# Three-layer modulated transformer: two attentions, a conformer block, gated feed-forwards

A Trainium2 kernel in raw Bass, and a series of changes to it. Each change is traced through the code, then its result is given.

The kernel runs six sub-layers in a row: attention at `s` 0 and 2, a conformer block at 4 and gated feed-forwards at 1, 3 and 5, each between a pre-norm and a post-norm. Weights arrive by DMA in eight rotating units, and the scalar and vector engines split fp32 operands into high and low parts so that the tensor engine can form each weight product from three matmuls per block. PSUM holds `Y`, four banks for the output rows, and `work`, four banks for intermediate products; `mix` is an SBUF area whose columns are reused by each sub-layer. Pool computes the reciprocal norms, initialises `acc` and loads gains. The engines run separate instruction streams, and all order between them comes from counting semaphores such as `alo`, `v_ev`, `pT_ev` and `y0_done`.

## The inputs

The reference program's inputs, by name, type and shape:

~~~text
x: float32 [1, 256, 1024]
c: float32 [1, 1024]
rel_bias: float32 [32, 8]
ada_w: float32 [2, 1024, 6144]
ada_b: float32 [2, 6144]
norm_g: float32 [2, 4, 1024]
moba_w_qkv: float32 [1, 1024, 3072]
moba_w_o: float32 [1, 1024, 1024]
diff_w_qkv: float32 [1, 1024, 3072]
diff_w_o: float32 [1, 1024, 1024]
diff_lambda: float32 [1, 4, 64]
diff_subln_g: float32 [1, 128]
ffn_w_in: float32 [2, 1024, 5632]
ffn_w_out: float32 [2, 2816, 1024]
c_2: float32 [1, 1024]
mod_w_2: float32 [1, 1024, 6144]
mod_b_2: float32 [1, 6144]
norm_pre_mix_2: float32 [1, 1024]
norm_post_mix_2: float32 [1, 1024]
norm_pre_ffn_2: float32 [1, 1024]
norm_post_ffn_2: float32 [1, 1024]
a_pw1_w_2: float32 [1, 1024, 2048]
a_pw1_b_2: float32 [1, 2048]
a_dw_w_2: float32 [1, 31, 1024]
a_dw_b_2: float32 [1, 1024]
a_ln_g_2: float32 [1, 1024]
a_ln_b_2: float32 [1, 1024]
a_pw2_w_2: float32 [1, 1024, 1024]
a_pw2_b_2: float32 [1, 1024]
b_group_w_2: float32 [0, 4, 256, 256]
b_group_b_2: float32 [0, 1024]
b_scale_2: float32 [0, 1024]
c_in_w_2: float32 [0, 1024, 3072]
c_conv_w_2: float32 [0, 3, 1024]
c_out_w_2: float32 [0, 1024, 1024]
f_up_w_2: float32 [1, 1024, 5632]
f_dw_w_2: float32 [1, 3, 5632]
f_dw_b_2: float32 [1, 5632]
f_down_w_2: float32 [1, 2816, 1024]
~~~

## The kernel

This version passes the check below. Parts that the changes do not touch are left out, as marked.

~~~python
from contextlib import ExitStack
import concourse.bass as bass
from concourse import mybir
F32 = mybir.dt.float32
F32R = mybir.dt.float32r
ALU = mybir.AluOpType
ACT = mybir.ActivationFunctionType
AX = mybir.AxisListType
P = 128
S = 256
D = 1024
H = 8
KT = D // P
TT = S // P
FT = 22
FF = FT * P
CONV = 31
NP = 13
EPS, LN_EPS = 1e-6, 1e-5
LAMBDA_INIT = 0.8 - 0.6 * 0.7408182206817179
REL = 384
BLK = 512
NBLK = 6 * D // BLK
PADW = S + CONV - 1
LAST = 5
NORM, PW1B, DWB, LNG, LNB, SUB = 0, 48, 64, 72, 80, 88
FDW, ADW = 89, 89 + 8 * FT
COLS = ADW + CONV * KT
PAR_ROWS = (16, 89, 4 * FT, 4 * FT, 16 * KT, 15 * KT)
USE = {0: (0, 0, 0, 0), 1: (4, 4, 4, 4), 2: (15, 15, 15, 4), 3: (19, 19, 19, 8),
       4: (30, 30, 30, 8), 5: (34, 34, 32, 10)}
ROWS = {0: 0, 1: 8, 2: 30, 3: 38, 5: 60}
STEPS = {1: 0, 3: 22, 4: 44, 5: 52}
HEADS = {0: 0, 2: 8}
NI_A, NI_F, NI_C = H // 2, FT // 2, KT // 2
def build(nc, x, c, rel_bias, ada_w, ada_b, norm_g, moba_w_qkv, moba_w_o, diff_w_qkv, diff_w_o,
# ... lines 37 to 40 left out
    with ExitStack() as ctx:
        def sb(name, shape, dt=F32):
            return ctx.enter_context(nc.sbuf_tensor(name, shape, dt))
        def sem(name):
            return ctx.enter_context(nc.semaphore(name))
        rel_rows = nc.dram_tensor("rel_rows", (H, P, REL), F32, kind="Internal").ap()
# ... lines 47 to 70 left out
        Y = ctx.enter_context(nc.psum_tensor("Y", [P, 4, 512], F32))
        work = ctx.enter_context(nc.psum_tensor("work", [P, 4, 512], F32))
# ... lines 73 to 77 left out
        pT = mix[:, 1792:2176]
        oraw = mix[:, 2176:2432]
        osc = mix[:, 2432:2688]
        lam_in, lam_pr = oraw, osc[:, 0:128]
        yG = mix[:, 0:TT * D].rearrange("p (t n) -> p t n", t=TT)
        gate_of = {n: mix[:, at:at + 2 * S].rearrange("p (j n) -> p j n", j=2)
                   for n, at in ((1, 0), (3, 0), (5, 0), (4, 2176))}
        act32 = mix[:, 512:512 + 2 * S].rearrange("p (j n) -> p j n", j=2)
        upad = mix[:, 0:2 * PADW].rearrange("p (j n) -> p j n", j=2)
        cacc = mix[:, 576:576 + 2 * S].rearrange("p (j n) -> p j n", j=2)
        b2row = mix[0:1, 1152:1152 + D]
        ln_mean = mix[:, 0:S]
        ln_diag = mix[:, 576:576 + S].rearrange("p (t n) -> p t n", t=TT)
        convT = head_bias[:, :, 0:S]
        tap_hi = head_bias[:, :, S:S + CONV]
        tap_lo = head_bias[:, :, S + 32:S + 32 + CONV]
        tap_parts = head_bias[:, :, S:S + 64].rearrange("p t (w c) -> p t w c", w=2)[:, :, :, 0:NP]
        part = xs[:, :, 576:576 + S]
        diag = [w[:, 6:8, :].rearrange("p u (m n) -> p (u m) n", n=P) for w in (whi, wlo)]
        prow = xs[:, 0, 0:6 * P].rearrange("p (g n) -> p g n", g=6)
        onehot = xs[0:32, 1, 0:REL]
        relrow = xs[0:H, 1, REL:2 * REL]
        par_bank = [Y[:, 3, :], work[:, 0, :], work[:, 1, :], work[:, 2, :], Y[:, 1, :], Y[:, 2, :]]
        ssx, msx, rsx = small[:, 0:2], small[:, 2:4], small[:, 4:6]
        ssy, msy, rsy = small[:, 6:8], small[:, 8:10], small[:, 10:12]
        mhalf, eps2 = small[:, 12:13], small[:, 13:14]
        mmax, mneg = small[:, 14:18], small[:, 18:22]
        msum, mrec = small[:, 22:26], small[:, 26:30]
        lrec = small[:, 30:32]
        sso, mso, rso = small[:, 32:34], small[:, 34:36], small[:, 36:38]
        subg = small[:, 38:39]
        lamv, lame, lamf = small[:, 40:42], small[:, 42:44], small[:, 44:46]
        lneps, ln_ms, ln_rs = small[:, 48:49], small[:, 50:52], small[:, 52:54]
        ld = [sem(f"unit_loaded{u}") for u in range(8)]
        hi = [sem(f"unit_hi{u}") for u in range(8)]
        lo = [sem(f"unit_lo{u}") for u in range(8)]
        used = [sem(f"unit_multiplied{u}") for u in range(8)]
        ada_ld = [sem(f"ada_loaded{k}") for k in range(4)]
        gemv = sem("gemv_steps")
        acc_zero, acc_bias = sem("acc_zero"), sem("acc_bias")
        c_loaded, par_loaded, x_loaded = sem("c_loaded"), sem("par_loaded"), sem("x_loaded")
        rel_loaded, rel_mm, rel_row = sem("rel_loaded"), sem("rel_mm"), sem("rel_row")
# ... lines 120 to 151 left out
        block = ctx.enter_context(nc.Block())
        def need(eng, s, v):
            if not (isinstance(v, int) and v <= 0):
                eng.wait_ge(s, v)
# ... lines 156 to 173 left out
        def _(sp):
            def load(u, n, src):
# ... lines 176 to 178 left out
                if len(src.shape) == 3:
                    dst = dst.rearrange("p (k n) -> p k n", k=KT)
                sp.dma_start(dst, src).then_inc(ld[u], 16)
            def col_unit(w, at):
                return w[:, bass.ds(at, P)].rearrange("(k p) n -> p k n", p=P)
            def row_unit(w, at):
                return w[bass.ds(at, P), :]
# ... lines 186 to 272 left out
            for t in range(TT):
                sp.wait_ge(x_ready, 2 * LAST + t + 1)
                sp.dma_start(out[0, t * P:(t + 1) * P, :], xt[:, t, :]).then_inc(stored, 16)
            sp.wait_ge(stored, 16 * TT)
        @block.gpsimd
        def _(pool):
            pool.memset(ident[:], 0.0).then_inc(id_zero, 1)
            pool.wait_ge(id_zero, 1)
            pool.affine_select(out=ident[:], in_=ident[:], compare_op=ALU.not_equal, fill=1.0, base=0,
                               pattern=[[-1, P]], channel_multiplier=1).then_inc(consts, 1)
            pool.memset(ones[:], 1.0).then_inc(consts, 1)
            pool.memset(mhalf, -0.5).then_inc(consts, 1)
            pool.memset(eps2, 2 * EPS).then_inc(consts, 1)
            pool.memset(lneps, LN_EPS).then_inc(consts, 1)
            def row(src):
                return bass.AP(src.tensor, src.offset, [[0, P], [1, D]])
            def acc_init(layer):
                if layer:
                    pool.wait_ge(mod_gf, layer)
                pool.memset(acc[:], 0.0).then_inc(acc_zero, 1)
                pool.wait_ge(acc_zero, layer + 1)
                bias = ada_b[layer:layer + 1, :] if layer < 2 else mod_b_2[0:1, :]
                pool.dma_start(acc[0:1, :], bias).then_inc(acc_bias, 16)
            def gains(layer):
                need(pool, x_ready, 4 * layer)
                post = ((norm_g[layer, 1], norm_g[layer, 3]) if layer < 2
                        else (norm_post_mix_2[0], norm_post_ffn_2[0]))
                for g, src in zip((Ga, Gf), post):
                    pool.dma_start(g[:], row(src)).then_inc(gain_loaded, 16)
                if layer == 2:
                    pool.dma_start(b2row, a_pw2_b_2[0:1, :]).then_inc(b2_loaded, 16)
            def rstd(ss, ms, rs, ss_done, ms_done, rs_done, at, t):
                pool.wait_ge(ss_done, at + 1)
                pool.tensor_scalar(ms[:, t:t + 1], ss[:, t:t + 1], EPS, None, ALU.add).then_inc(ms_done, 1)
                pool.wait_ge(ms_done, at + 1)
                pool.tensor_tensor(rs[:, t:t + 1], ms[:, t:t + 1], mhalf, ALU.pow).then_inc(rs_done, 1)
            acc_init(0)
            pool.wait_ge(consts, 5)
            for s in range(LAST + 1):
                for t in range(TT):
                    rstd(ssx, msx, rsx, ssx_done, msx_done, rsx_done, 2 * s + t, t)
                if s % 2 == 0:
                    gains(s // 2)
                elif s < 5:
                    acc_init(s // 2 + 1)
                if s == 2:
                    def head_rstd(i):
                        for at in range(2 * TT):
                            t = at % TT
                            pool.wait_ge(oss, i * 4 + at + 1)
                            pool.tensor_tensor(mso[:, t:t + 1], sso[:, t:t + 1], eps2, ALU.add).then_inc(oms, 1)
                            pool.wait_ge(oms, i * 4 + at + 1)
                            pool.tensor_tensor(rso[:, t:t + 1], mso[:, t:t + 1], mhalf, ALU.pow)\
                                .then_inc(ors, 1)
                    with pool.Fori(0, NI_A) as i:
                        head_rstd(i)
                if s == 4:
                    pool.wait_ge(lms_done, 1)
                    pool.tensor_tensor(ln_rs, ln_ms, mhalf.broadcast_to([P, TT]), ALU.pow).then_inc(lrs_done, 1)
                for t in range(TT):
                    rstd(ssy, msy, rsy, ssy_done, msy_done, rsy_done, 2 * s + t, t)
        @block.tensor
        def _(pe):
            def col_product(dst, u, n, early=None):
                pe.wait_ge(lo[u], n + 1)
                for k in range(KT):
                    if early is not None and k % 2 == 0:
                        pe.wait_ge(hlo, 4 * early + k // 2 + 1)
                    ws = slice(k * P, (k + 1) * P)
                    for m, (w, h) in enumerate(((whi, h_hi), (whi, h_lo), (wlo, h_hi))):
                        mm = pe.matmul(dst, w[:, u, ws], h[:, k, :], start=(k == 0 and m == 0),
                                       stop=(k == KT - 1 and m == 2))
                mm.then_inc(used[u], 1)
            def row_product(a_h, a_l, u, n, first=False, end=False):
                pe.wait_ge(lo[u], n + 1)
                for t in range(TT):
                    ts = slice(t * P, (t + 1) * P)
                    for m, (a, w) in enumerate(((a_h, whi), (a_h, wlo), (a_l, whi))):
# ... lines 351 to 353 left out
                    if t == 0 and end:
                        mm.then_inc(y0_done, 1)
                mm.then_inc(used[u], 1)
            def mod_columns(base):
                for m in range(2 * KT):
# ... lines 359 to 369 left out
            def mod_gate_a(layer):
                pe.wait_ge(gemv, 8 * (NBLK * layer + 6))
                mod_gate(2 * D, mod_ga)
            def mod_rest(layer):
                pe.wait_ge(gemv, 8 * NBLK * (layer + 1))
                mod_columns(3 * D)
                pe.wait_ge(mod_ga_used, layer + 1)
                mod_gate(5 * D, mod_gf)
            def pre_norm(s):
# ... lines 379 to 382 left out
                for t in range(TT):
                    pe.wait_ge(xs_ready, 2 * s + t + 1)
                    for k in range(KT):
                        at = (k % 2) * S + t * P
                        mm = pe.transpose(work[:, k // 2, at:at + P], xs[:, t, k * P:(k + 1) * P], ident[:])
                        if t == TT - 1 and k % 2:
                            mm.then_inc(hT, 1)
            pe.wait_ge(consts, 5)
            for g, rows in enumerate(PAR_ROWS):
                if g == 0:
                    pe.wait_ge(c_loaded, 32)
                elif g == 1:
                    pe.wait_ge(par_loaded, 16 * 16)
                pe.transpose(par_bank[g][:, 0:rows], prow[0:rows, g, :],
                             ident[0:rows, 0:rows]).then_inc(par_T, 1)
            pe.wait_ge(rel_loaded, 48)
            pe.matmul(Y[0:H, 0, 0:REL], relt[:], onehot, start=True, stop=True).then_inc(rel_mm, 1)
            def attention(s):
                hb, rb, nb, nb3 = HEADS[s], ROWS[s], USE[s][0], USE[s][3]
                def head_out_T(T, n):
                    pe.wait_ge(osn, (T - hb) * 2 + 2)
                    pe.wait_ge(v_ev, n)
                    for t in range(TT):
                        mm = pe.transpose(work[:, 1, S + t * P:S + (t + 1) * P], osc[:, t * P:(t + 1) * P], ident[:])
                    mm.then_inc(oT_mm, 1)
                def probs_T(T, more=True):
                    pe.wait_ge(p_done, T * 2 + 2)
                    pe.wait_ge(qk_ev, (T + 2 if more else T + 1))
                    for m in range(3):
                        mm = pe.transpose(work[:, 0, m * P:(m + 1) * P], pr[:, 0, m * P:(m + 1) * P], ident[:])
                    mm.then_inc(pT_mm, 1)
                def head_values(i, j):
                    pe.wait_ge(pT_ev, i * 2 + (hb + j + 1))
                    pe.wait_ge(v_ev, i + (hb // 2 + 1))
                    need(pe, alo, i * 2 + (rb + j))
                    v0, v1 = (vv[:, t, j * P:(j + 1) * P] for t in range(TT))
                    if s == 0:
                        pe.matmul(work[:, 1, 0:P], v0, pT[:, 0:P], start=True, stop=True)
                        pe.matmul(work[:, 1, P:S], v0, pT[:, P:S], start=True, stop=False)
                        mm = pe.matmul(work[:, 1, P:S], v1, pT[:, S:3 * P], start=False, stop=True)
                    else:
                        pe.matmul(work[:, 1, 0:P], pT[:, 0:P], v0, start=True, stop=True)
                        pe.matmul(work[:, 1, P:S], pT[:, P:S], v0, start=True, stop=False)
                        mm = pe.matmul(work[:, 1, P:S], pT[:, S:3 * P], v1, start=False, stop=True)
                    mm.then_inc(pv_mm, 1)
                def scores(T):
                    pe.wait_ge(qk_ev, T + 1)
                    if s == 0:
                        need(pe, sb_done, T)
                        pe.matmul(work[:, 2, 0:P], qk[:, 0:P], qk[:, S:S + P], start=True, stop=True)
                        mm = pe.matmul(work[:, 2, P:3 * P], qk[:, P:S], qk[:, S:2 * S], start=True, stop=True)
                    else:
                        need(pe, sb_done, (T - hb) * 2 + HEADS[2])
                        for g in range(2):
                            half = slice(g * 64, (g + 1) * 64)
                            pe.matmul(work[:, 2 + g, 0:P], qk[half, 0:P], qk[half, S:S + P],
                                      start=True, stop=True)
                            mm = pe.matmul(work[:, 2 + g, P:3 * P], qk[half, P:S], qk[half, S:2 * S],
                                           start=True, stop=True)
                    mm.then_inc(s_mm, 1)
                def values(T, n):
# ... lines 444 to 449 left out
                    for t, units in ((0, (4, 6)), (1, (4, 5)), (1, (5, 6))):
# ... lines 451 to 453 left out
                        for k in range(KT):
                            ws = slice(k * P, (k + 1) * P)
                            for m, (h, w) in enumerate(((h_hi, whi), (h_lo, whi), (h_hi, wlo))):
                                mm = pe.matmul(dst, h[:, k, ts], w[:, u0:u1, ws],
                                               start=(k == 0 and m == 0), stop=(k == KT - 1 and m == 2))
                        if t:
                            mm.then_inc(used[u0], 1)
                def w_o(i, j, first=False, end=False):
                    pe.wait_ge(alo, i * 2 + (rb + j + 1))
                    row_product(a_hi[:, j, :], a_lo[:, j, :], 6 + j, i + nb3, first, end)
                def step(i, j):
                    T = i * 2 + (hb + j)
                    start = isinstance(i, int) and i == 0
                    need(pe, pT_ev, T - 1)
                    col_product(work[:, 0, 0:S], j, i + nb, s if start and j == 0 else None)
                    col_product(work[:, 0, S:2 * S], 2 + j, i + nb)
                    if s == 2 and not start:
                        head_out_T(T - 2, i + (hb // 2 + j))
                    if not (start and j == 0):
                        probs_T(T - 1)
                    scores(T)
                    if j:
                        head_values(i, 0)
                    elif not start:
                        head_values(i - 1, 1)
                    if not start:
                        w_o(i - 1, j, first=isinstance(i, int) and i == 1 and j == 0)
                    if j == 0:
                        values(T, i + nb)
                for i in range(2):
                    step(i, 0)
                    step(i, 1)
                with pe.Fori(2, NI_A) as i:
                    step(i, 0)
                    step(i, 1)
                T = hb + H
                if s == 2:
                    head_out_T(T - 2, T // 2)
                probs_T(T - 1, more=False)
                pe.wait_ge(sb_done, H if s == 0 else 2 * H + HEADS[2])
                mod_gate_a(s // 2)
                head_values(NI_A - 1, 1)
                w_o(NI_A - 1, 0)
                if s == 0:
                    pe.wait_ge(pT_ev, T)
                    mod_rest(s // 2)
                else:
                    pe.wait_ge(pT_ev, T)
                    mod_rest(s // 2)
                    head_out_T(T - 1, T // 2)
                w_o(NI_A - 1, 1, end=True)
            def gated(s):
                rb, fb, nb, nb2 = ROWS[s], STEPS[s], USE[s][0], USE[s][2]
                def down(i, j, first=False, end=False):
                    pe.wait_ge(alo, i * 2 + (rb + j + 1))
                    row_product(a_hi[:, j, :], a_lo[:, j, :], 4 + j, i + nb2, first, end)
                def step(i, j):
                    start = isinstance(i, int) and i == 0
                    before = i * 2 + j - 1
                    if not start:
                        if s == 5:
                            pe.wait_ge(cv_g, before)
                        else:
                            pe.wait_ge(gate_done, before + fb)
                    col_product(work[:, 2 * j, 0:S], j, i + nb, s if start and j == 0 else None)
                    if not start:
                        if s == 5:
                            pe.wait_ge(cv_u, before)
                        else:
                            pe.wait_ge(act_done, before + fb)
                    col_product(work[:, 2 * j + 1, 0:S], 2 + j, i + nb)
                    if j == 1:
                        down(i, 0, first=start)
                    elif not start:
                        down(i - 1, 1)
                def both(i, more):
                    step(i, 0)
                    step(i, 1)
                sweep(pe, 1, NI_F, s, both)
                if s < LAST:
                    pe.wait_ge(act_done, fb + FT - 1)
                    mod_first(s // 2 + 1)
                down(NI_F - 1, 1, end=True)
            def conformer():
                nb, fb = USE[4][0], STEPS[4]
                def conv(i, j):
                    T = i * 2 + j
# ... lines 541 to 554 left out
                def step(i, j):
                    start = isinstance(i, int) and i == 0
                    before = i * 2 + (j - 1 + fb)
                    if not start:
                        pe.wait_ge(act_done, before)
                    col_product(work[:, 2 * j, 0:S], j, i + nb, 4 if start and j == 0 else None)
                    if not start:
                        pe.wait_ge(gate_done, before)
                    col_product(work[:, 2 * j + 1, 0:S], 2 + j, i + nb)
                    if not start:
                        mean_sum(i * 2 + (j - 2), first=isinstance(i, int) and i == 1 and j == 0)
                    if j:
                        conv(i, 0)
                    elif not start:
                        conv(i - 1, 1)
# ... lines 570 to 584 left out
                mod_gate_a(2)
                pe.wait_ge(ln_dg, TT)
                for t in range(TT):
                    mm = pe.matmul(work[:, 1, t * P:(t + 1) * P], ones[:], ln_diag[:, t, :], start=True, stop=True)
# ... lines 589 to 612 left out
        def _(act):
            def prep(u, n):
                act.wait_ge(ld[u], n * 16 + 16)
                need(act, used[u], n)
                act.activation(whi[:, u, :], raw[:, u, :], ACT.Copy).then_inc(hi[u], 1)
            def params(dst, src, s):
                act.dma_start(dst, src).then_inc(s, 16)
            def rows(src):
                return src.rearrange("a (r p) -> (a r) p", p=P)
# ... lines 622 to 645 left out
            act.wait_ge(rel_row, 1)
            act.dma_start(rel_rows, relrow.unsqueeze(1).broadcast_to([H, P, REL])).then_inc(rel_stored, 16)
            for u in range(4, 6):
                prep(u, 0)
# ... lines 650 to 653 left out
            def pre_norm(s):
# ... lines 655 to 679 left out
                high(3)
            def post_norm(s, u, n):
                for t in range(TT):
                    if t == 0:
                        act.wait_ge(y0_done, s + 1)
                    else:
                        act.wait_ge(used[u], n + 1)
                    act.activation(xs[:, t, :], Y[:, 2 * t:2 * t + 2, :].rearrange("p a b -> p (a b)"),
                                   ACT.Square, scale=D ** -0.5,
                                   accum_out=ssy[:, t:t + 1]).then_inc(ssy_done, 1)
            def attention(s):
                hb, rb, nb, nb3 = HEADS[s], ROWS[s], USE[s][0], USE[s][3]
                ne = 2 if s == 0 else 4
                def probs_T(T):
                    act.wait_ge(pT_mm, T + 1)
                    need(act, pv_mm, T)
                    act.activation(pT, work[:, 0, 0:3 * P], ACT.Copy).then_inc(pT_ev, 1)
                def out_hi(i, j):
                    if s == 0:
                        act.wait_ge(pv_mm, i * 2 + (hb + j + 1))
                        src, by = work[:, 1, 0:S], 1.0
                    else:
# ... lines 702 to 705 left out
                def squares(T):
                    act.wait_ge(ocp, T - hb + 1)
                    for t in range(TT):
                        need(act, oT_mm, T - hb)
                        act.activation(osc[:, t * P:(t + 1) * P], oraw[:, t * P:(t + 1) * P], ACT.Square,
                                       scale=0.125, accum_out=sso[:, t:t + 1]).then_inc(oss, 1)
                def step(i, j, more):
                    T = i * 2 + (hb + j)
                    start = isinstance(i, int) and i == 0
                    first = start and j == 0
                    act.wait_ge(used[2 + j], i + (nb + 1))
                    need(act, s_mm, T)
                    act.activation(qk, work[:, 0, :], ACT.Copy).then_inc(qk_ev, 1)
                    if s == 2 and not start:
                        out_hi(i - 1, j)
                    if not first:
                        probs_T(T - 1)
                    if more:
                        prep(j, i + (nb + 1))
                        prep(2 + j, i + (nb + 1))
                    act.wait_ge(ng_done, T + 1)
                    for q, (a, b) in enumerate(((0, P), (P, 3 * P))):
                        for g in range(ne // 2):
                            m = q * (ne // 2) + g
                            act.activation(pr[:, g, a:b], pr[:, g, a:b], ACT.Exp, bias=mneg[:, m:m + 1],
                                           accum_out=msum[:, m:m + 1]).then_inc(ex_done, 1)
                    if not first:
                        if s == 2:
                            squares(T - 1)
                        elif j:
                            out_hi(i, 0)
                        else:
                            out_hi(i - 1, 1)
                    prep(6 + j, i + nb3)
                    if j == 0:
                        act.wait_ge(used[5], i + (nb + 1))
                        need(act, pv_mm, T)
                        act.activation(mix[:, 512:1024], work[:, 1, :], ACT.Copy).then_inc(v_ev, 1)
                    if more:
                        prep(4 + j, i + (nb + 1))
# ... lines 746 to 753 left out
                T = hb + H
# ... lines 755 to 760 left out
            def gated(s):
                rb, fb, nb, nb2 = ROWS[s], STEPS[s], USE[s][0], USE[s][2]
                gate = gate_of[s]
                def step(i, j, more):
                    start = isinstance(i, int) and i == 0
                    F = i * 2 + (fb + j)
                    if not start:
                        prep(4 + j, i + nb2)
                    act.wait_ge(used[j], i + (nb + 1))
                    if not start:
                        act.wait_ge(act_done, F - 1)
                    if s == 5:
                        act.wait_ge(taps_ready, i * 2 + (3 * KT + j + 1))
                        act.activation(gate[:, j, :], work[:, 2 * j, 0:S], ACT.Identity, scale=taps[:, j, 4:5],
                                       bias=taps[:, j, 6:7]).then_inc(cv_g0, 1)
                        if more:
                            prep(j, i + (nb + 1))
                        act.wait_ge(cv_g, i * 2 + (j + 1))
                        act.activation(gate[:, j, :], gate[:, j, :], ACT.Silu).then_inc(gate_done, 1)
                    else:
                        act.activation(gate[:, j, :], work[:, 2 * j, 0:S], ACT.Silu).then_inc(gate_done, 1)
                        if more:
                            prep(j, i + (nb + 1))
                    if more:
                        prep(2 + j, i + (nb + 1))
                    act.wait_ge(act_done, F + 1)
                    need(act, used[4 + j], i + nb2)
                    act.activation(a_hi[:, j, :], act32[:, j, :], ACT.Copy).then_inc(ahi, 1)
                def both(i, more):
                    step(i, 0, more)
                    step(i, 1, more)
                sweep(act, 1, NI_F, s, both)
            def conformer():
                nb, fb = USE[4][0], STEPS[4]
                gate = gate_of[4]
                for j in range(2):
                    act.wait_ge(used[6 + j], USE[4][3])
                act.wait_ge(cols_ready, len(PAR_ROWS) - 1)
                act.activation(tap_hi.bitcast(F32R), cols[:, ADW:ADW + CONV * KT]
                               .rearrange("p (c t) -> p t c", t=KT), ACT.Copy).then_inc(thi, 1)
                def step(i, j, more):
                    start = isinstance(i, int) and i == 0
                    T = i * 2 + j
                    F = T + fb
                    if more:
                        prep(j, i + (nb + 1))
                    act.wait_ge(used[2 + j], i + (nb + 1))
                    act.wait_ge(taps_ready, i * 6 + (3 * j + 3))
                    if not start:
                        act.wait_ge(act_done, F - 1)
                    act.activation(gate[:, j, :], work[:, 2 * j + 1, 0:S], ACT.Sigmoid,
                                   bias=taps[:, j, 32:33]).then_inc(gate_done, 1)
                    if more:
                        prep(2 + j, i + (nb + 1))
                    act.wait_ge(act_done, F + 1)
                    need(act, diag_used, T * NP - NP)
                    act.activation(u_hi[:, j, :], upad[:, j, :], ACT.Copy).then_inc(uhi, 1)
                    for m in range(NP):
                        if not (start and j == 0):
                            act.wait_ge(diag_used, T * NP + (m + 1 - NP))
                        for w in range(2):
                            d = act.activation(diag[w][:, m, :], ident[:], ACT.Copy,
                                               scale=taps[:, j, 36 + w * NP + m:37 + w * NP + m])
                        d.then_inc(diag_done, 1)
# ... lines 825 to 865 left out
        def _(dve):
# ... lines 867 to 885 left out
            for b in range(4):
                for q in range(KT):
                    gemv_step(0, b, q)
                if b == 1:
# ... lines 890 to 896 left out
                    dve.wait_ge(rel_mm, 1)
                    dve.tensor_tensor(relrow, Y[0:H, 0, 0:REL], relrow, ALU.add).then_inc(rel_row, 1)
                if b > 1:
                    prep(2 * b - 4, 0)
# ... lines 901 to 927 left out
                                      h_hi[:, hs, :].rearrange("p k n -> p (k n)").bitcast(F32),
                                      ALU.subtract).then_inc(hlo, 1)
            def gate_a(s):
                dve.wait_ge(mod_ga, s // 2 + 1)
                dve.wait_ge(gain_loaded, 32 * (s // 2 + 1))
                dve.tensor_tensor(Ga[:], work[:, 2:4, :].rearrange("p a b -> p (a b)"), Ga[:],
                                  ALU.mult).then_inc(mod_ga_used, 1)
            def gate_f(s):
                columns(s + 1)
                dve.wait_ge(mod_gf, s // 2 + 1)
                dve.tensor_tensor(Gf[:], work[:, 2:4, :].rearrange("p a b -> p (a b)"), Gf[:],
                                  ALU.mult).then_inc(mod_gf_used, 1)
            def post_norm(s):
                G, G_used = (Ga, mod_ga_used) if s % 2 == 0 else (Gf, mod_gf_used)
                dve.wait_ge(G_used, s // 2 + 1)
                for t in range(TT):
                    dve.wait_ge(ssy_done, 2 * s + t + 1)
                    dve.tensor_tensor(yG[:, t, :], Y[:, 2 * t:2 * t + 2, :].rearrange("p a b -> p (a b)"), G[:],
                                      ALU.mult).then_inc(y_tmp, 1)
                    dve.wait_ge(y_tmp, 2 * s + t + 1)
                    dve.wait_ge(rsy_done, 2 * s + t + 1)
                    if s == 0:
                        dve.wait_ge(x_loaded, 32)
                    dve.scalar_tensor_tensor(xt[:, t, :], yG[:, t, :], rsy[:, t:t + 1], xt[:, t, :], ALU.mult,
                                             ALU.add).then_inc(x_ready, 1)
            def attention(s):
                hb, rb, nb, nb3 = HEADS[s], ROWS[s], USE[s][0], USE[s][3]
                def out_lo(i, j):
                    R = i * 2 + (rb + j)
                    dve.wait_ge(ahi, R + 1)
                    high = a_hi[:, j, :].bitcast(F32)
                    if s == 0:
                        dve.tensor_tensor(a_lo[:, j, :], work[:, 1, 0:S], high, ALU.subtract).then_inc(alo, 1)
                    else:
                        dve.scalar_tensor_tensor(a_lo[:, j, :], work[:, 1, S:2 * S], subg, high, ALU.mult,
                                                 ALU.subtract).then_inc(alo, 1)
                def copy_out(T):
                    dve.wait_ge(pv_mm, T + 1)
                    dve.tensor_copy(oraw, work[:, 1, 0:S]).then_inc(ocp, 1)
                def norm_out(T):
                    for t in range(TT):
                        dve.wait_ge(ors, (T - hb) * 2 + (t + 1))
                        dve.wait_ge(ocp, T - hb + 1)
                        dve.tensor_scalar(osc[:, t * P:(t + 1) * P], oraw[:, t * P:(t + 1) * P],
                                          rso[:, t:t + 1], None, ALU.mult).then_inc(osn, 1)
                def softmax(T, h, between):
                    ng = 1 if s == 0 else 2
# ... lines 975 to 1009 left out
                def step(i, j, more):
                    T = i * 2 + (hb + j)
                    start = isinstance(i, int) and i == 0
                    first = start and j == 0
                    def sums(q0, q1):
                        if s == 0:
                            for q in range(q0, q1):
                                gemv_step(0, i * 2 + (4 + j), q)
                    sums(0, 4)
                    if s == 2 and not start:
                        out_lo(i - 1, j)
                    def between():
                        if s == 2 and not first:
                            copy_out(T - 1)
                        if more:
                            prep(j, i + (nb + 1))
                            prep(2 + j, i + (nb + 1))
                    softmax(T, i * 2 + j, between)
                    if not first:
                        if s == 2:
                            norm_out(T - 1)
                        elif j:
                            out_lo(i, 0)
                        else:
                            out_lo(i - 1, 1)
                    prep(6 + j, i + nb3)
                    sums(4, 8)
                    if more:
                        prep(4 + j, i + (nb + 1))
# ... lines 1039 to 1042 left out
                T = hb + H
# ... lines 1044 to 1053 left out
            def lam_and_gain():
                dve.wait_ge(lam_loaded, 16)
                lam = lam_in.rearrange("p (a b n) -> p a b n", a=2, b=2)
                dve.tensor_tensor(lam_pr.rearrange("p (a n) -> p a n", a=2), lam[:, :, 0, :], lam[:, :, 1, :],
                                  ALU.mult).then_inc(lam_seq, 1)
                dve.wait_ge(lam_seq, 1)
                dve.tensor_reduce(lamv, lam_pr.rearrange("p (a n) -> p a n", a=2), AX.X, ALU.add).then_inc(lam_seq, 1)
                dve.wait_ge(lam_exp, 1)
                dve.tensor_tensor(lamf[:, 1:2], lame[:, 0:1], lame[:, 1:2], ALU.subtract).then_inc(lam_seq, 1)
                dve.wait_ge(lam_seq, 3)
                dve.tensor_scalar(lamf[:, 0:1], lamf[:, 1:2], LAMBDA_INIT, None, ALU.add).then_inc(lam_seq, 1)
                dve.tensor_scalar(subg, cols[:, SUB:SUB + 1], (1.0 - LAMBDA_INIT) * 2 ** 0.5, None, ALU.mult).then_inc(lam_seq, 1)
                dve.wait_ge(lam_seq, 5)
            def gated(s):
# ... lines 1068 to 1070 left out
                def step(i, j, more):
                    start = isinstance(i, int) and i == 0
                    t1 = i * 2 + (j + 1)
                    F = i * 2 + (fb + j)
# ... lines 1075 to 1085 left out
                    if s == 5:
# ... lines 1087 to 1096 left out
                        dve.scalar_tensor_tensor(gt[:, 2:S], g[:, 0:S - 2], taps[:, j, 0:1], gt[:, 2:S],
                                                 ALU.mult, ALU.add).then_inc(cv_g, 1)
                        dve.wait_ge(used[2 + j], i + (nb + 1))
                        dve.tensor_scalar(ut, u[:, 0:S], taps[:, j, 5:6], taps[:, j, 7:8], ALU.mult,
                                          ALU.add).then_inc(cv_seq, 1)
# ... lines 1102 to 1112 left out
                    else:
                        if more:
                            prep(j, i + (nb + 1))
                        sums(2)
                        dve.wait_ge(used[2 + j], i + (nb + 1))
                        dve.wait_ge(gate_done, F + 1)
                        dve.tensor_tensor(act32[:, j, :], work[:, 2 * j + 1, 0:S], gate[:, j, :],
# ... lines 1120 to 1122 left out
                        sums(3)
                    dve.wait_ge(ahi, i * 2 + (rb + j + 1))
                    dve.wait_ge(act_done, F + 1)
                    dve.tensor_tensor(a_lo[:, j, :], act32[:, j, :], a_hi[:, j, :].bitcast(F32),
                                      ALU.subtract).then_inc(alo, 1)
                def both(i, more):
                    step(i, 0, more)
# ... lines 1130 to 1133 left out
            def conformer():
# ... lines 1135 to 1143 left out
                def combine(i, j):
                    T = i * 2 + j
# ... lines 1146 to 1149 left out
                def step(i, j, more):
                    start = isinstance(i, int) and i == 0
                    T = i * 2 + j
                    F = T + fb
                    dve.tensor_scalar(taps[:, j, 0:CONV].rearrange("p (c t) -> p c t", t=1),
                                      adw[:, :, bass.ds(T, 1)], 1.0, None, ALU.mult).then_inc(taps_ready, 1)
                    dve.tensor_scalar(taps[:, j, CONV:CONV + 3].rearrange("p (c t) -> p c t", t=1),
                                      bias[:, :, bass.ds(T, 1)], 1.0, None, ALU.mult).then_inc(taps_ready, 1)
                    need(dve, diag_done, T * NP - NP)
                    dve.tensor_scalar(taps[:, j, 36:36 + 2 * NP].rearrange("p (t w c) -> p t w c", t=1, w=2),
                                      tap_parts[:, bass.ds(T, 1), :, :], 1.0, None, ALU.mult).then_inc(taps_ready, 1)
                    if more:
                        prep(j, i + (nb + 1))
                    dve.wait_ge(taps_ready, i * 6 + (3 * j + 3))
                    dve.wait_ge(gate_done, F + 1)
                    u = upad[:, j, :]
                    dve.scalar_tensor_tensor(u[:, CONV - 1:PADW], work[:, 2 * j, 0:S], taps[:, j, 31:32],
                                             gate[:, j, :], ALU.add, ALU.mult).then_inc(act_done, 1)
                    if more:
                        prep(2 + j, i + (nb + 1))
                    dve.wait_ge(act_done, F + 1)
                    dve.wait_ge(uhi, T + 1)
                    dve.tensor_tensor(u_lo[:, j, :], u, u_hi[:, j, :].bitcast(F32), ALU.subtract).then_inc(ulo, 1)
                    n = T * (CONV - NP)
                    for c, m in enumerate(range(NP, CONV)):
                        w = taps[:, j, m:m + 1]
                        sums = cacc[:, c % 2, :]
                        if c == 0:
                            v = dve.tensor_scalar(sums, u[:, m:m + S], w, taps[:, j, 33:34], ALU.mult, ALU.add)
                        elif c == 1:
                            v = dve.tensor_scalar(sums, u[:, m:m + S], w, None, ALU.mult)
                        else:
                            dve.wait_ge(tap_seq, n + (c - 1))
                            v = dve.scalar_tensor_tensor(sums, u[:, m:m + S], w, sums, ALU.mult, ALU.add)
                        v.then_inc(tap_seq, 1)
                    if j:
                        combine(i, 0)
                    elif not start:
                        combine(i - 1, 1)
                    dve.wait_ge(tap_seq, n + (CONV - NP))
                    dve.tensor_tensor(part[:, j, :], cacc[:, 0, :], cacc[:, 1, :], ALU.add).then_inc(part_done, 1)
# ... lines 1191 to 1223 left out
            for s in range(LAST + 1):
# ... lines 1225 to 1227 left out
                if s in (2, 4, 5):
                    for j in range(2):
                        prep(4 + j, USE[s][2])
                if s in (2, 4):
                    for q in range(KT):
                        gemv_step(s // 2, NBLK - 1, q)
                if s in (0, 2):
                    if s == 0:
                        dve.wait_ge(bias_loaded, 32)
                    else:
                        lam_and_gain()
                    attention(s)
                    post_norm(s)
                elif s == 4:
                    conformer()
                    post_norm(s)
                else:
                    gated(s)
                    post_norm(s)
def relative_constants():
    import math
    import numpy as np
    buckets, exact, far = 32, 16, 2048
    rel = (S - 1) - np.arange(REL)
    n = np.maximum(rel, 0)
    nf = np.maximum(n, 1).astype(np.float32)
    large = exact + (np.log(nf / np.float32(exact)) / np.float32(math.log(far / exact))
                     * np.float32(buckets - exact)).astype(np.int32)
    bucket = np.where(n < exact, n, np.minimum(large, buckets - 1))
    onehot = ((np.arange(buckets)[:, None] == bucket[None, :]) & (rel >= 0)).astype(np.float32)
    fill = np.broadcast_to(np.where(rel >= 0, 0.0, -1e30).astype(np.float32), (H, REL))
    return np.ascontiguousarray(onehot), np.ascontiguousarray(fill)
_INS = ["x", "c", "rel_bias", "ada_w", "ada_b", "norm_g", "moba_w_qkv", "moba_w_o", "diff_w_qkv",
        "diff_w_o", "diff_lambda", "diff_subln_g", "ffn_w_in", "ffn_w_out", "c_2", "mod_w_2", "mod_b_2",
# ... lines 1262 to 1264 left out
def kernel(**inputs):
# ... lines 1266 to 1272 left out
    for name, a in given.items():
        arrays[f"in_{name}"] = a
        args.append(nc.dram_tensor(f"in_{name}", a.shape, mybir.dt.from_np(a.dtype), kind="ExternalInput").ap())
    out = nc.dram_tensor("out", (1, S, D), F32, kind="ExternalOutput").ap()
# ... lines 1277 to 1280 left out
~~~

## The check

Each version is built for the chip and then run in the instruction-level simulator with its race detector on. The run must end, and the outputs must be finite and agree with the reference within bounds. A version can fail by a data race (a PSUM bank conflict among them), a semaphore race, a deadlock, NaN or inf, wrong values, a read of memory that it has not written, or a refusal by the build. The simulator fills memory that was never written with NaN and refuses most reads of bytes that still belong to an earlier tile.

## Change 1, to the kernel above

~~~diff
--- before.py
+++ after.py
@@ -414,7 +414,8 @@
                 def head_values(i, j):
                     pe.wait_ge(pT_ev, i * 2 + (hb + j + 1))
                     pe.wait_ge(v_ev, i + (hb // 2 + 1))
-                    need(pe, alo, i * 2 + (rb + j))
+                    if s == 2:
+                        need(pe, alo, i * 2 + (rb + j - 1 + 1 - 1))
                     v0, v1 = (vv[:, t, j * P:(j + 1) * P] for t in range(TT))
                     if s == 0:
                         pe.matmul(work[:, 1, 0:P], v0, pT[:, 0:P], start=True, stop=True)
~~~

In `attention`, `head_values` no longer waits on `alo` when `s == 0`, and when `s == 2` it waits for a count one lower than before. Two things are to be checked: whether with `s == 0` `out_lo`'s read of `work[:, 1, 0:S]` for the previous head precedes the new matmuls there, and whether with `s == 2` `copy_out`'s read of that region does.

With `s == 0`, `out_lo(0, 0)` on the vector engine reads `work[:, 1, 0:S]` and signals only `alo`, from 0 to 1. It is issued in that engine's `step(0, 1)`, after `softmax` of head 1. The tensor engine rewrites those columns in `head_values(0, 1)`, called from `step(1, 0)`, where the old wait asked for 0 + (0 + 1) = 1. The waits left on that path are `lo[0]`, `lo[2]`, `p_done`, `qk_ev`, `sb_done`, `pT_ev` and `v_ev`. `out_lo` raises none of them, the preparations issued after it are of units 7 and 5, and `w_o(0, 0)`, which does wait for `alo`, comes later. The matmul can therefore write while the subtraction reads the same bank, which the Trainium skill's PSUM page calls a collision.

With `s == 2`, `head_out_T(T - 2, ...)` waits for `osn`; `norm_out` raises it after waiting for `ocp`, so `copy_out` precedes. Yet `out_lo(0, 0)` reads `work[:, 1, S:2 * S]`, the same bank, taking `alo` to 31, while `head_values(0, 1)` asks for 30. This second fault comes later, since `attention(0)` runs first.

Verdict: it fails with a data race.

Result: the version failed with a data race.

~~~text
PsumBankConflict: PSUM bank conflict (core 0): PE WRITE(work) and the earlier DVE READ(work) both use PSUM bank 5, partitions 0-31, and nothing orders them: the earlier instruction is DVE instruction #89 and engine PE is only synchronized with DVE instructions through #88. Two engines may not access one 2048-byte PSUM bank within the same 32-partition quadrant at the same time, reads included and whether or not their bytes overlap (here partitions 0-127 on DVE and 0-127 on PE): the bank is one single-ported RAM per partition and the hardware does not arbitrate. On trn2 the NEFF runs to completion and NRT reports TRAINIUM_NC_ERROR_TYPE_PSUM_COLLISION (NRT_EXEC_COMPLETED_WITH_ERR, code 1004), a colliding read can return corrupted data and a colliding Activation or DVE write is mostly dropped; measured for every pairing of a PE write, an Activation read or write and a DVE read or write in one block, clean across quadrants and across banks. Order the two with a semaphore wait, or put them on different banks. (neuron-cc's scheduler fences such pairs, in a pass concourse does not run; Tile serializes the accesses to each PSUM bank.)
[cut]
~~~

## Change 2, to the kernel above

~~~diff
--- before.py
+++ after.py
@@ -399,9 +399,9 @@
             pe.matmul(Y[0:H, 0, 0:REL], relt[:], onehot, start=True, stop=True).then_inc(rel_mm, 1)
             def attention(s):
                 hb, rb, nb, nb3 = HEADS[s], ROWS[s], USE[s][0], USE[s][3]
-                def head_out_T(T, n):
+                def head_out_T(T):
                     pe.wait_ge(osn, (T - hb) * 2 + 2)
-                    pe.wait_ge(v_ev, n)
+                    pe.wait_ge(v_ev, HEADS[2] // 2 + 1)
                     for t in range(TT):
                         mm = pe.transpose(work[:, 1, S + t * P:S + (t + 1) * P], osc[:, t * P:(t + 1) * P], ident[:])
                     mm.then_inc(oT_mm, 1)
@@ -468,7 +468,7 @@
                     col_product(work[:, 0, 0:S], j, i + nb, s if start and j == 0 else None)
                     col_product(work[:, 0, S:2 * S], 2 + j, i + nb)
                     if s == 2 and not start:
-                        head_out_T(T - 2, i + (hb // 2 + j))
+                        head_out_T(T - 2)
                     if not (start and j == 0):
                         probs_T(T - 1)
                     scores(T)
@@ -488,7 +488,7 @@
                     step(i, 1)
                 T = hb + H
                 if s == 2:
-                    head_out_T(T - 2, T // 2)
+                    head_out_T(T - 2)
                 probs_T(T - 1, more=False)
                 pe.wait_ge(sb_done, H if s == 0 else 2 * H + HEADS[2])
                 mod_gate_a(s // 2)
@@ -500,7 +500,7 @@
                 else:
                     pe.wait_ge(pT_ev, T)
                     mod_rest(s // 2)
-                    head_out_T(T - 1, T // 2)
+                    head_out_T(T - 1)
                 w_o(NI_A - 1, 1, end=True)
             def gated(s):
                 rb, fb, nb, nb2 = ROWS[s], STEPS[s], USE[s][0], USE[s][2]
@@ -937,13 +937,17 @@
                 dve.wait_ge(mod_gf, s // 2 + 1)
                 dve.tensor_tensor(Gf[:], work[:, 2:4, :].rearrange("p a b -> p (a b)"), Gf[:],
                                   ALU.mult).then_inc(mod_gf_used, 1)
-            def post_norm(s):
+            def post_norm(s, u, n):
                 G, G_used = (Ga, mod_ga_used) if s % 2 == 0 else (Gf, mod_gf_used)
                 dve.wait_ge(G_used, s // 2 + 1)
                 for t in range(TT):
-                    dve.wait_ge(ssy_done, 2 * s + t + 1)
+                    if t == 0:
+                        dve.wait_ge(y0_done, s + 1)
+                    else:
+                        dve.wait_ge(used[u], n + 1)
                     dve.tensor_tensor(yG[:, t, :], Y[:, 2 * t:2 * t + 2, :].rearrange("p a b -> p (a b)"), G[:],
                                       ALU.mult).then_inc(y_tmp, 1)
+                for t in range(TT):
                     dve.wait_ge(y_tmp, 2 * s + t + 1)
                     dve.wait_ge(rsy_done, 2 * s + t + 1)
                     if s == 0:
@@ -1237,13 +1241,13 @@
                     else:
                         lam_and_gain()
                     attention(s)
-                    post_norm(s)
+                    post_norm(s, 7, USE[s][3] + NI_A - 1)
                 elif s == 4:
                     conformer()
-                    post_norm(s)
+                    post_norm(s, 7, USE[4][3] + 1)
                 else:
                     gated(s)
-                    post_norm(s)
+                    post_norm(s, 5, USE[s][2] + NI_F - 1)
 def relative_constants():
     import math
     import numpy as np
~~~

`head_out_T` now waits for a fixed `v_ev` count, and the vector engine's `post_norm` waits on `y0_done` and `used[u]` instead of `ssy_done`, computing both `yG` products first. Two things are to be checked: whether every `v_ev` copy of `work[:, 1, :]` precedes the transposes into its second half, and whether `Y` is complete and `yG`'s columns of `mix` are free at each product.

The scalar engine's copy of `work[:, 1, :]` raises `v_ev` to 5 + i in trip i of `attention(2)`. In `step(1, 1)` the transposes must follow count 6, but the wait asks for 5. `osn` at 4 reaches back only to `squares(9)`, which the scalar engine issues before that copy. That is a fault, but `head_out_T` runs only with `s == 2`, after the first `post_norm`.

In `post_norm(0, ...)`, `y0_done` at 1 follows the last product into `Y[:, 0:2, :]`, and `used[7]` at 4 follows the one into `Y[:, 2:4, :]`, so the sums are complete. The matmuls that read `pT` and `vv` come earlier in the tensor engine's order, so those columns of `mix` are free.

A third place decides. The scalar engine's `post_norm` also waits for `y0_done` at 1 and then squares `Y[:, 2 * t:2 * t + 2, :]`. The replaced wait on `ssy_done` put the vector engine's read behind that square. Now one count releases both engines onto the same two banks. The Trainium skill's PSUM page says that two reads collide as well and are not arbitrated.

Verdict: it fails with a data race.

Result: the version failed with a data race.

~~~text
PsumBankConflict: PSUM bank conflict (core 0): Activation READ(Y) and the earlier DVE READ(Y) both use PSUM bank 0, partitions 0-31, and nothing orders them: the earlier instruction is DVE instruction #221 and engine Activation is only synchronized with DVE instructions through #217. Two engines may not access one 2048-byte PSUM bank within the same 32-partition quadrant at the same time, reads included and whether or not their bytes overlap (here partitions 0-127 on DVE and 0-127 on Activation): the bank is one single-ported RAM per partition and the hardware does not arbitrate. On trn2 the NEFF runs to completion and NRT reports TRAINIUM_NC_ERROR_TYPE_PSUM_COLLISION (NRT_EXEC_COMPLETED_WITH_ERR, code 1004), a colliding read can return corrupted data and a colliding Activation or DVE write is mostly dropped; measured for every pairing of a PE write, an Activation read or write and a DVE read or write in one block, clean across quadrants and across banks. Order the two with a semaphore wait, or put them on different banks. (neuron-cc's scheduler fences such pairs, in a pass concourse does not run; Tile serializes the accesses to each PSUM bank.)
[cut]
~~~

## Change 3, to the kernel above

~~~diff
--- before.py
+++ after.py
@@ -399,9 +399,9 @@
             pe.matmul(Y[0:H, 0, 0:REL], relt[:], onehot, start=True, stop=True).then_inc(rel_mm, 1)
             def attention(s):
                 hb, rb, nb, nb3 = HEADS[s], ROWS[s], USE[s][0], USE[s][3]
-                def head_out_T(T, n):
+                def head_out_T(T):
                     pe.wait_ge(osn, (T - hb) * 2 + 2)
-                    pe.wait_ge(v_ev, n)
+                    pe.wait_ge(v_ev, HEADS[2] // 2 + 1)
                     for t in range(TT):
                         mm = pe.transpose(work[:, 1, S + t * P:S + (t + 1) * P], osc[:, t * P:(t + 1) * P], ident[:])
                     mm.then_inc(oT_mm, 1)
@@ -468,7 +468,7 @@
                     col_product(work[:, 0, 0:S], j, i + nb, s if start and j == 0 else None)
                     col_product(work[:, 0, S:2 * S], 2 + j, i + nb)
                     if s == 2 and not start:
-                        head_out_T(T - 2, i + (hb // 2 + j))
+                        head_out_T(T - 2)
                     if not (start and j == 0):
                         probs_T(T - 1)
                     scores(T)
@@ -488,7 +488,7 @@
                     step(i, 1)
                 T = hb + H
                 if s == 2:
-                    head_out_T(T - 2, T // 2)
+                    head_out_T(T - 2)
                 probs_T(T - 1, more=False)
                 pe.wait_ge(sb_done, H if s == 0 else 2 * H + HEADS[2])
                 mod_gate_a(s // 2)
@@ -500,7 +500,7 @@
                 else:
                     pe.wait_ge(pT_ev, T)
                     mod_rest(s // 2)
-                    head_out_T(T - 1, T // 2)
+                    head_out_T(T - 1)
                 w_o(NI_A - 1, 1, end=True)
             def gated(s):
                 rb, fb, nb, nb2 = ROWS[s], STEPS[s], USE[s][0], USE[s][2]
~~~

`head_out_T` loses its count argument and always waits for `v_ev` to reach `HEADS[2] // 2 + 1`. Two things are to be checked: whether in `step` with `j == 1` the latest `v_ev` copy of `work[:, 1, :]` precedes the transposes into `work[:, 1, S:2 * S]`, and whether the calls with `j == 0` and after the loop also follow the copy that they overwrite.

The scalar engine copies `work[:, 1, :]` to `mix[:, 512:1024]` once per trip, at `j == 0`, and raises `v_ev`. `attention(0)` leaves the count at 4, so trip i of `attention(2)` makes it 5 + i. The first call with `j == 1` is `head_out_T(9)` in `step(1, 1)`. It must follow the copy of trip 1, count 6, but `HEADS[2] // 2 + 1` is 5, already reached in trip 0. The wait for `osn` at 4 leads back through `ors` and `oss` to `squares(9)`; in the scalar engine's `step(1, 0)` that comes first, then `prep(6 + j, i + nb3)`, then the copy. `pT_ev` at 10 is raised earlier still, and units 1 and 3 were prepared in `step(0, 1)`. The transposes can therefore write the bank that the copy is reading, a collision by the Trainium skill's PSUM page.

For `j == 0` with i = 1, count 5 is the copy needed. For i of 2 and 3, `head_values(i - 1, 0)` of the trip before has already waited for i + 4. After the loop, `head_values(3, 0)` has waited for 8, the last copy. Those calls stay ordered; `step(1, 1)` does not.

Verdict: it fails with a data race.

Result: the version failed with a data race.

~~~text
PsumBankConflict: PSUM bank conflict (core 0): PE WRITE(work) and the earlier Activation READ(work) both use PSUM bank 5, partitions 0-31, and nothing orders them: the earlier instruction is Activation instruction #290 and engine PE is only synchronized with Activation instructions through #288. Two engines may not access one 2048-byte PSUM bank within the same 32-partition quadrant at the same time, reads included and whether or not their bytes overlap (here partitions 0-127 on Activation and 0-127 on PE): the bank is one single-ported RAM per partition and the hardware does not arbitrate. On trn2 the NEFF runs to completion and NRT reports TRAINIUM_NC_ERROR_TYPE_PSUM_COLLISION (NRT_EXEC_COMPLETED_WITH_ERR, code 1004), a colliding read can return corrupted data and a colliding Activation or DVE write is mostly dropped; measured for every pairing of a PE write, an Activation read or write and a DVE read or write in one block, clean across quadrants and across banks. Order the two with a semaphore wait, or put them on different banks. (neuron-cc's scheduler fences such pairs, in a pass concourse does not run; Tile serializes the accesses to each PSUM bank.)
[cut]
~~~
